# A change to a kernel

A Trainium2 kernel in raw Bass. Each change is traced through the code before it is run; then its result is given, and at the end why.

## The inputs

From the reference program:

~~~python
D_MODEL = 1024
BATCH = 1
SEQ = 512
DEPTH = 2
HEAD_DIM = 128
MIX = D_MODEL // 2
GM_CHUNK = 128
GM_HEADS = MIX // HEAD_DIM
S5_GROUP = 16
S5_GROUPS = MIX // S5_GROUP
S5_STATE = 64
S5_DT_MIN = 1e-3
S5_DT_MAX = 1e-1
ML_HEADS = MIX // HEAD_DIM
ML_CHUNK = 128
CONV_W = 4
MB_HEADS = MIX // HEAD_DIM
MB_BLOCK = 256
MB_TOPK = 3
MB_QBLOCK = 16
ROPE_THETA = 10000.0
N_MEM = 256
XA_HEADS = 4
XA_HEAD_DIM = D_MODEL // XA_HEADS
XA_DIM = XA_HEADS * XA_HEAD_DIM
N_GROUPS = 4
EXP_PER_GROUP = 4
N_EXPERTS = N_GROUPS * EXP_PER_GROUP
EXP_FF = D_MODEL // 4
EXP_TOPK = 2
EPS = 1e-6
N_EVEN = (DEPTH + 1) // 2
N_ODD = DEPTH // 2
EVEN_IN = 3 * MIX
ODD_IN = 7 * MIX + 2 * ML_HEADS
kernel_name = 'hybrid_gmlp_s5_mlstm_moba_hmoe'
_gather_blocks = jax.vmap(jax.vmap(lambda blocks, ids: blocks[ids]))
~~~

The reference program's inputs, by name, type and shape:

~~~text
x: float32 [1, 512, 1024]
mem: float32 [1, 256, 1024]
mem_norm_g: float32 [1024]
w_mem_kv: float32 [1024, 2048]
norm_mix_g: float32 [2, 1024]
norm_xa_g: float32 [2, 1024]
norm_ffn_g: float32 [2, 1024]
xa_wq: float32 [2, 1024, 1024]
xa_wo: float32 [2, 1024, 1024]
xa_qn_g: float32 [2, 256]
xa_kn_g: float32 [2, 256]
moe_w_grp: float32 [2, 1024, 4]
moe_b_grp: float32 [2, 4]
moe_w_exp: float32 [2, 1024, 16]
moe_b_exp: float32 [2, 16]
moe_w1: float32 [2, 16, 1024, 256]
moe_w3: float32 [2, 16, 1024, 256]
moe_w2: float32 [2, 16, 256, 1024]
ev_w_in: float32 [1, 1024, 1536]
ev_w_out: float32 [1, 1024, 1024]
gm_ws: float32 [1, 4, 128, 128]
gm_bs: float32 [1, 4, 128]
gm_ln_g: float32 [1, 512]
s5_lam_re: float32 [1, 32, 64]
s5_lam_im: float32 [1, 32, 64]
s5_b_re: float32 [1, 32, 64, 16]
s5_b_im: float32 [1, 32, 64, 16]
s5_c_re: float32 [1, 32, 16, 64]
s5_c_im: float32 [1, 32, 16, 64]
s5_d: float32 [1, 512]
s5_log_step: float32 [1, 32]
s5_w_glu: float32 [1, 512, 512]
s5_b_glu: float32 [1, 512]
od_w_in: float32 [1, 1024, 3592]
od_w_out: float32 [1, 1024, 1024]
ml_conv_w: float32 [1, 4, 1024]
ml_conv_b: float32 [1, 1024]
ml_b_if: float32 [1, 8]
ml_hn_g: float32 [1, 512]
mb_qn_g: float32 [1, 128]
mb_kn_g: float32 [1, 128]
~~~

## The kernel

This version passes the check below. Parts that the changes do not touch are left out, as marked.

~~~python
from contextlib import ExitStack
import concourse.bass as bass
import numpy as np
from concourse import mybir
F32 = mybir.dt.float32
F32R = mybir.dt.float32r
I32 = mybir.dt.int32
U32 = mybir.dt.uint32
ACT = mybir.ActivationFunctionType
ALU = mybir.AluOpType
AX = mybir.AxisListType
P = 128
# ... lines 13 to 15 left out
EPS = 1e-6
UPTO = "all"
STAGES = ["mix0", "xa0", "moe0", "mix1", "xa1", "all"]
def uses_of_banks(layers):
# ... lines 20 to 23 left out
    def moe(l):
        return [(f"ffn_norm{l}", 8), (f"route{l}", 1), (f"rank{l}", 1), (f"idx{l}", 1)]
# ... lines 26 to 28 left out
    steps += [("mix_norm1", 8), ("dq", 4), ("if", 1), ("dk", 4), ("ifT", 2), ("qk", 8), ("col", 1),
              ("v", 4), ("og", 4), ("dv", 4), ("dT", 8), ("mlh0", 5), ("mlh1", 5), ("num0", 4), ("mlh2", 5), ("mlh3", 5),
              ("num1", 4), ("ms0", 4), ("ms1", 4), ("mp0", 4), ("ms2", 4), ("mp1", 4), ("ms3", 4), ("mp2", 4),
              ("mp3", 4), ("ycT", 4), ("out1", 8)]
    steps += attention(1) + moe(1)
    first, n = {}, 0
    for name, k in steps:
        first[name] = n
        n += k
    return first
def program(nc, A, out):
    T, D = A["x"].shape[1:]
    MIX = D // 2
    TT, KT = T // P, D // P
    NM = A["mem"].shape[1]
    MT = NM // P
    H, HD = 4, 128
# ... lines 46 to 49 left out
    NE, FF = A["moe_w1"].shape[1], A["moe_w1"].shape[3]
    NX = T // P - 1
    NI = NE + 2 * T // P
    XA_SCALE = float(XD) ** -0.5
    HD_SCALE = float(HD) ** -0.5
    first = uses_of_banks(2)
    RING = 4
    ctx = ExitStack()
    with ctx:
# ... lines 59 to 70 left out
        E = {i: sb(f"E{i}", [P, 4096]) for i in (0, 1, 2, 4)}
        E5 = sb("E5", [P, G * (LC + 1) * GI])
        E[3] = sb("E3", [P, 4096])
        h = sb("h", [P, TT, D])
        W = [sb(f"W{i}", [P, KT, 512]) for i in range(2)]
        whi = [sb(f"whi{i}", [P, 512], F32R) for i in range(RING)]
        wlo = [sb(f"wlo{i}", [P, 512], F32R) for i in range(RING)]
# ... lines 78 to 81 left out
        after = sb("after", [P, P])
        before = sb("before", [P, P])
# ... lines 84 to 108 left out
        pos = sb("pos", [P, 2, 4], U32)
        itemi = sb("itemi", [P, 8], U32)
        gate = sb("gate", [P, 2, 4])
        slots = sb("slots", [P, NI], U32)
        idx = sb("idx", [P, 2], U32)
        xs = [nc.dram_tensor(f"xs{l}", [T, D], F32).ap() for l in range(2)]
        ybuf = [nc.dram_tensor(f"ybuf{l}", [NI * P, D], F32).ap() for l in range(2)]
# ... lines 116 to 122 stand in the diff
        idx_ready pool_waited xg_in0 xg_in1 xt_filled xt_ready hid_filled silu_ready hid_ready ht_filled ht_ready
        y_filled0 y_filled1 y_ready0 y_ready1 y_stored0 y_stored1 y_gathered0 y_gathered1 y_gathered2 y_gathered3
        h_half h_combined""".split()
        M = [{n: sem(f"{n}_{l}") for n in per_layer} for l in range(2)]
        block = ctx.enter_context(nc.Block())
        def bank(u):
            return banks[u % 8]
# ... lines 130 to 134 left out
        def await_filled(eng, u):
            eng.wait_ge(filled[u % 8], u // 8 + 1)
        def evac(ins, u):
            ins.then_inc(evacuated[u % 8], 1)
        def taken(eng, u):
            eng.wait_ge(evacuated[u % 8], u // 8 + 1)
        def taken_all(eng, name, n):
            for u in range(first[name] + max(0, n - 8), first[name] + n):
                taken(eng, u)
# ... lines 144 to 168 left out
        def panel(name, src, last):
            pnum[name] = len(panels)
            panels.append((src, last))
# ... lines 172 to 178 left out
        for l in range(2):
            if l == 1:
                q0 = 4 * MIX + 8
                for n, (s, k, c) in enumerate((("dq", 3, q0), ("dk", 3, q0 + 512), ("qk", 3, 0), ("qk", 7, 512),
                                               ("v", 3, 1024), ("og", 3, 1536), ("dv", 3, q0 + 1024))):
                    panel(f"od{n}", w_od[:, :, c:c + 512], first[s] + k)
                for n in range(2):
                    panel(f"out1{n}", w_odo[:, :, n * 512:(n + 1) * 512], first["out1"] + 4 * n + 3)
# ... lines 187 to 197 left out
        split_panels = [f"{w}0{n}" for w in ("wq", "wo") for n in range(2)] + [f"od{n}" for n in range(7)] + \
# ... lines 199 to 201 left out
        def await_ring(eng, s_):
            i, k = divmod(s_ - RING, KT)
# ... lines 204 to 208 left out
        two_parts = [first["xa_norm0"] + k for k in range(8)] + [first["o0"] + k for k in range(8)] + \
                    [first["mix_norm1"] + k for k in range(8)] + [first[f"mp{n}"] + 3 for n in range(4)] + \
                    [first["ycT"] + k for k in range(4)] + [first["xa_norm1"] + k for k in range(8)] + \
# ... lines 212 to 217 left out
        def v3(buf, a, lo=0, hi=None):
            hi = buf.shape[1] if hi is None else hi
            return buf[:, lo:hi].rearrange("p (a b) -> p a b", a=a)
# ... lines 221 to 242 left out
        SO = v3(E5, 4, 2112, 2112 + 2048)
# ... lines 244 to 249 left out
        hh = v3(E[1], 4, 0, 2048)
        hsq = v3(E[1], 4, 2048, 4096)
# ... lines 252 to 288 left out
        for lo in (0, NS):
# ... lines 290 to 292 left out
        for lo, b1, b2, c1, c2 in ((0, "s5_b_re", "s5_b_im", "s5_c_re", "s5_c_im"),
                                   (NS, "s5_b_im", "s5_b_re", "s5_c_im", "s5_c_re")):
# ... lines 295 to 314 left out
        xlo = {"q": v3(E4r, KT), "o": v3(E1r, KT), "od": v3(E2r, KT), "out1": v3(E5r, KT, 0, KT * T)}
        xhi, ohi = v3(xTr, KT), v3(E0r, KT)
# ... lines 317 to 327 left out
        lngain, hngain = E[4][:, 3584:4096], sm[:, 0:512]
# ... lines 329 to 331 left out
        dsq, dstd, drec = st[:, 132:164], st[:, 164:196], st[:, 196:228]
# ... lines 333 to 354 left out
        def _(sp):
# ... lines 356 to 360 left out
            def experts(l):
# ... lines 362 to 375 left out
                sp.wait_ge(S["spare_rows"], 16 * 2 * (NI - NE) * P // NM)
# ... lines 377 to 380 left out
                last_pair = sp.value_load(tab[0:1, 60:61], min_val=NE // 2 - 1, max_val=NI // 2 - 1)
# ... lines 382 to 399 left out
            for lo in (0, NS):
                sp.dma_start(B2[lo:lo + NS], B1[NS - lo:2 * NS - lo]).then_inc(S["s5_b2"], 16)
            for dst, src in small:
                sp.dma_start(dst, src, allow_slow_non_contiguous=True).then_inc(S["small_in"], 16)
            sp.dma_start(wsN, A["gm_ws"][0].rearrange("h t s -> t h s")).then_inc(S["wide_in"], 16)
            for p in range(2, len(panels)):
# ... lines 406 to 415 left out
                if p + 1 == {0: pnum["out01"] + 1, 1: pnum["wo01"] + 1, 3: pnum["out11"] + 1, 4: pnum["wo11"] + 1}.get(stage):
# ... lines 417 to 427 left out
        def _(pool):
            p_ = Chain(pool, "p_step")
            def select(t, base, pattern, mult, op, fill):
                p_(pool.affine_select(out=t, in_=t, compare_op=op, fill=fill, base=base, pattern=pattern,
# ... lines 432 to 434 left out
            for t, value in ((ident, 0.0), (perm, 0.0), (after, 0.0), (before, 0.0), (strict, 1.0), (ones, 1.0),
                             (halfpi, TWO_PI / 4), (sgn, 1.0), (nsgn, -1.0)):
                p_(pool.memset(t[:], value))
# ... lines 438 to 445 left out
            p_(pool.iota(iot[:], pattern=[[1, P]], base=0, channel_multiplier=0))
            p_(pool.iota(toki[:], pattern=[[0, 2], [P, TT]], base=0, channel_multiplier=1))
            p_(pool.tensor_copy(tokf[:], toki[:]))
            p_(pool.tensor_copy(iof[:], iot[:]))
            pool.sem_inc(S["consts_ready"], 1)
            pool.memset(E[0][:], 0.0).then_inc(S["zeros_ready"], 1)
            taken(pool, first["ws"])
            wsv = v3(wsT, 4)
            p_(pool.affine_select(out=wsv, in_=wsv, compare_op=ALU.is_ge, fill=0.0, base=0, pattern=[[0, 4], [1, P]],
                                  channel_multiplier=-1), "ws_masked")
            await_filled(pool, first["mixed"] + 3)
            p_(pool.memset(headsel, 0.0))
            p_(pool.affine_select(out=headsel, in_=headsel, compare_op=ALU.not_equal, fill=1.0, base=0,
                                  pattern=[[-1, 4], [0, P]], channel_multiplier=1), "ws_masked")
            def experts(l):
# ... lines 461 to 464 left out
                def gather(q, par):
                    if not isinstance(q, int):
                        wait_alone(m["xt_filled"], q * 4 + (2 * par - 2))
                    pool.tensor_copy(idx[:, par:par + 1], slots[:, bass.ds(q * 2 + par, 1)]).then_inc(m["idx_ready"], 1)
                    wait_alone(m["idx_ready"], q * 2 + (par + 1))
                    pool.indirect_dma_start(xg[par], None, xs[l],
                                            bass.IndirectOffsetOnAxis(ap=idx[:, par:par + 1], axis=0))\
                        .then_inc(m[f"xg_in{par}"], 16)
                pool.wait_ge(m["slots_ready"], 1)
# ... lines 474 to 477 left out
                last_pair = pool.value_load(tab[0:1, 60:61], min_val=NE // 2 - 1, max_val=NI // 2 - 1)
# ... lines 479 to 481 left out
                pool.wait_ge(m["pos_ready"], 1)
# ... lines 483 to 485 left out
                    for j in range(2):
                        pool.indirect_dma_start(Yg[j][:, t, :], None, ybuf[l],
                                                bass.IndirectOffsetOnAxis(ap=pos[:, j, t:t + 1], axis=0))\
                            .then_inc(m[f"y_gathered{t}"], 16)
            taken_all(pool, "kv1", 6)
            for l in range(2):
# ... lines 492 to 500 stand in the diff
                                           ALU.subtract).then_inc(S["w_lo"], 1)
            if stage >= 1:
                low_parts("wq00", "wq01", "wo00", "wo01")
# ... lines 504 to 510 stand in the diff
                experts(1)
        NORMS = {"mem": 0, "mix_norm0": 1, "xa_norm0": 2, "ffn_norm0": 3, "mix_norm1": 4, "xa_norm1": 5, "ffn_norm1": 6}
        @block.tensor
        def _(pe):
            def transpose_gain_norm(name):
                u0 = first[name]
# ... lines 517 to 525 left out
            def tokens_gemm(name, panel_names, lhsT, kt, order=None):
                u = first[name]
                for pn in panel_names:
                    panel_in(pe, pn)
                    for t in range(TT):
                        claim(pe, u)
                        for k in range(kt):
                            ins = pe.matmul(bank(u)[:, :], lhsT(k, t), slot(pn)[:, k, :], start=(k == 0),
                                            stop=(k == kt - 1))
                        fill(ins, u)
                        u += 1
            def split_gemm(u, panel_name, hi, lo, x_ready=None, weights_first=False):
                for t in range(TT):
                    claim(pe, u + t)
                for k in range(KT):
                    s_ = step(panel_name, k)
                    if x_ready:
                        taken(pe, x_ready(k))
                    pe.wait_ge(S["w_lo"], s_ + 1)
                    wh, wl = whi[s_ % RING], wlo[s_ % RING]
                    xh, xl = hi[:, k, :], lo[:, k, :]
                    for t in range(TT):
                        c = slice(t * P, (t + 1) * P)
                        if weights_first:
                            passes = ((wh[:, c], xh), (wh[:, c], xl), (wl[:, c], xh))
                        else:
                            passes = ((xh[:, c], wh[:, :]), (xh[:, c], wl[:, :]), (xl[:, c], wh[:, :]))
                        for n, (a, b) in enumerate(passes):
                            ins = pe.matmul(bank(u + t)[:, :], a, b, start=(k == 0 and n == 0),
                                            stop=(k == KT - 1 and n == 2))
                        if k == KT - 1:
                            fill(ins, u + t)
                    if k < KT - 1:
                        ins.then_inc(S["w_used"], 1)
# ... lines 560 to 579 left out
            taken_all(pe, "memT", 4)
# ... lines 581 to 628 left out
            taken_all(pe, "mix_norm0", 8)
# ... lines 630 to 640 left out
            pe.wait_ge(S["wide_in"], 16)
# ... lines 642 to 651 left out
            taken_all(pe, "mixed", 4)
# ... lines 653 to 658 left out
            taken_all(pe, "s5u", 4)
# ... lines 660 to 666 left out
            taken_all(pe, "uj", 8)
# ... lines 668 to 674 left out
            taken_all(pe, "ucT", 4)
            taken_all(pe, "bT", 8)
# ... lines 677 to 771 left out
            def experts(l):
# ... lines 773 to 849 left out
                last_pair = pe.value_load(tab[0:1, 60:61], min_val=NE // 2 - 1, max_val=NI // 2 - 1)
# ... lines 851 to 865 left out
            split_gemm(first["dq"], "od0", xhi, xlo["od"], lambda k: first["mix_norm1"] + k)
            u = first["if"]
            claim(pe, u)
            for t in range(TT):
                for n, x_ in enumerate((xhi, xlo["od"])):
# ... lines 871 to 874 left out
            split_gemm(first["dk"], "od1", xhi, xlo["od"])
            taken(pe, first["if"])
# ... lines 877 to 882 left out
            for n in range(2):
                split_gemm(first["qk"] + 4 * n, f"od{2 + n}", xhi, xlo["od"], weights_first=True)
            u = first["col"]
            claim(pe, u)
            pe.wait_ge(S["ml_rows"], 1)
# ... lines 888 to 892 left out
            split_gemm(first["v"], "od4", xhi, xlo["od"])
            split_gemm(first["og"], "od5", xhi, xlo["od"])
            split_gemm(first["dv"], "od6", xhi, xlo["od"])
            pe.wait_ge(S["d_norm"], 1)
# ... lines 897 to 904 left out
            pe.wait_ge(S["qk_ready"], 8)
            taken_all(pe, "v", 4)
            for n in range(H):
# ... lines 908 to 917 left out
                for t in range(TT):
                    u = first[f"num{n // 2}"] + t
                    claim(pe, u)
                    for n2 in (n - 1, n):
                        for s_ in range(t + 1):
                            taken(pe, first[f"mlh{n2}"] + 1 + s_)
# ... lines 924 to 927 left out
            taken_all(pe, "dT", 8)
# ... lines 929 to 934 left out
            def moba_out(n):
                pe.wait_ge(S["mo_probs"], 4 * (n + 1))
                for b, ks in enumerate(((0,), (1, 3), (2,))):
                    u = first[f"mp{n}"] + b
# ... lines 939 to 945 left out
                u = first[f"mp{n}"] + 3
                claim(pe, u)
                for b in range(3):
                    taken(pe, first[f"mp{n}"] + b)
# ... lines 950 to 957 left out
            moba_out(H - 1)
            pe.wait_ge(S["hh_ready"], 1)
            for n in range(4):
                u = first["ycT"] + n
                claim(pe, u)
                for t in range(TT):
                    ins = pe.transpose(bank(u)[:, t * P:(t + 1) * P], hh[:, t, n * P:(n + 1) * P], ident[:])
                fill(ins, u)
            for n in range(2):
                split_gemm(first["out1"] + 4 * n, f"out1{n}", xhi, xlo["out1"],
                           lambda k: first["ycT"] + k if k < 4 else first[f"mp{k - 4}"] + 3)
            if stage == 3:
                return
            attention(1)
            if stage == 4:
                return
            experts(1)
        @block.scalar
        def _(act):
            a_ = Chain(act, "a_step")
            def h_is_ready(name, t):
                before_ = {"xa_norm0": "out0", "ffn_norm0": "wo0", "xa_norm1": "out1", "ffn_norm1": "wo1"}
# ... lines 980 to 983 left out
                else:
                    taken(act, first[before_[name]] + 4 + t)
# ... lines 986 to 988 left out
            def weights(name, k0, k1):
                p = pnum[name]
                act.wait_ge(landed[p % 2], 16 * (p // 2 + 1))
                for k in range(k0, k1):
                    s_ = step(name, k)
                    await_ring(act, s_)
                    act.activation(whi[s_ % RING][:, :], slot(name)[:, k, :], ACT.Copy).then_inc(S["w_hi"], 1)
            def weights_between(a, b):
                weights(a, RING, KT)
                if b:
                    weights(b, 0, RING)
# ... lines 1000 to 1012 left out
            def root(name):
                n = NORMS[name]
                act.wait_ge(S["mean_ready"], n + 1)
                act.activation(std[:, n, :], ssq[:, n, :], ACT.Sqrt).then_inc(S["std_ready"], 1)
            def norm(name, between=None):
                if name != "mix_norm0":
                    table(ACT.Sqrt)
# ... lines 1020 to 1024 left out
                gain, lo = {"mix": ("norm_mix_g", 0), "xa_": ("norm_xa_g", 0), "ffn": ("norm_ffn_g", 0)}[name[0:3]]
                lo = 8 * int(name[-1])
                if first[name] in two_parts:
                    for k in range(KT):
                        high_part(first[name] + k, xhi[:, k, :], col(gain, lo + k))
                    return
                for k in range(0, KT, 2):
                    u = first[name] + k
                    await_filled(act, u)
                    evac(act.activation(xT[:, k, :], bank(u)[:, :], ACT.Copy, scale=col(gain, lo + k)), u)
            def copies(name, n0, n1, dst, step=1):
                for n in range(n0, n1, step):
                    u = first[name] + n
                    await_filled(act, u)
                    evac(act.activation(dst(n), bank(u)[:, :], ACT.Copy), u)
# ... lines 1040 to 1046 left out
            act.activation(std[:, 0, 0:MT], ssq[:, 0, 0:MT], ACT.Sqrt).then_inc(S["std_ready"], 1)
# ... lines 1048 to 1062 left out
            taken(act, first["kv1"] + 1)
# ... lines 1064 to 1067 left out
            act.wait_ge(S["hmean_ready"], 1)
            act.activation(xnm[:, 0:8], xmx[:, 0:8], ACT.Sqrt).then_inc(S["hstd_ready"], 1)
            for n in range(8):
# ... lines 1071 to 1074 left out
                evac(act.activation(E[1][:, 512 * n:512 * n + 512], bank(u)[:, :], ACT.Copy), u)
            for n in range(8):
                u = first["w"] + n
                await_filled(act, u)
                evac(act.activation(E[3][0:GI, 512 * n:512 * n + 512], bank(u)[0:GI, :], ACT.Copy), u)
# ... lines 1080 to 1083 left out
            for n in range(4):
                u = first["memKT"] + n
                await_filled(act, u)
                evac(act.activation(memKT[:, 2 * n:2 * n + 2, :].rearrange("p a b -> p (a b)"), bank(u)[:, :], ACT.Copy), u)
# ... lines 1088 to 1091 left out
            for n in range(8):
# ... lines 1093 to 1095 left out
                evac(act.activation(dst, bank(u)[:, :], ACT.Gelu_apprx_tanh), u)
# ... lines 1097 to 1101 left out
            act.activation(xrec, xsum, ACT.Sqrt).then_inc(S["ln_sq"], 1)
# ... lines 1103 to 1114 left out
            for n in range(4):
                u = first["yT"] + n
                await_filled(act, u)
                evac(act.activation(yT[:, n, :].rearrange("p (c j) -> p j c", j=LC),
                                    bank(u)[:, :].rearrange("p (j c) -> p j c", j=LC), ACT.Copy), u)
            for n in range(4):
                u = first["glu"] + n
                await_filled(act, u)
                evac(act.activation(sg[:, n, :], bank(u)[:, :], ACT.Sigmoid, bias=col("s5_b_glu", n)), u)
            if stage == 0:
                return
            def head_squares(l, half):
                for t in range(TT):
                    taken(act, first[f"q{l}"] + 4 * half + t)
                    for n in range(2 * half, 2 * half + 2):
                        a_(act.activation(junk[:, 0:XD], qtok[:, t, n * XD:(n + 1) * XD], ACT.Square,
                                          accum_out=dsq[:, 4 * t + n:4 * t + n + 1]), "hd_sq")
            def attention(l):
                norm(f"xa_norm{l}", lambda: weights(f"wq{l}0", 0, RING))
# ... lines 1134 to 1138 left out
                for k in range(0, KT, 2):
                    u = first[f"qT{l}"] + k
                    await_filled(act, u)
                    evac(act.activation(qT[:, k, :], bank(u)[:, :], ACT.Copy, scale=g2[:, 2 * l:2 * l + 1]), u)
                head_squares(l, 1)
                act.wait_ge(S["hmean_ready"], (2, 5)[l])
                act.activation(dstd[:, 0:16], dsq[:, 0:16], ACT.Sqrt).then_inc(S["hstd_ready"], 1)
                table(ACT.Exp)
                for t in range(TT):
                    for hp in range(2):
                        u = first[f"sc{l}"] + 2 * t + hp
                        act.wait_ge(S["max_ready"], (0, 24)[l] + 2 * t + hp + 1)
                        for n in range(2):
                            c = 4 * t + 2 * hp + n
                            ins = act.activation(prob[:, t, 2 * hp + n, :], bank(u)[:, n * NM:(n + 1) * NM], ACT.Exp,
                                                 bias=xnm[:, c:c + 1], scale=drec[:, c:c + 1], accum_out=xsum[:, c:c + 1])
                        evac(ins, u)
# ... lines 1156 to 1160 left out
            def experts(l):
# ... lines 1162 to 1182 left out
                last_pair = act.value_load(tab[0:1, 60:61], min_val=NE // 2 - 1, max_val=NI // 2 - 1)
# ... lines 1184 to 1192 left out
            norm("mix_norm1", lambda: weights("od0", 0, RING))
            act.dma_start(hngain, A["ml_hn_g"][0].partition_broadcast(P)).then_inc(S["wide_in"], 16)
# ... lines 1195 to 1201 left out
            act.wait_ge(S["hmean_ready"], 3)
            act.activation(dstd, dsq, ACT.Sqrt).then_inc(S["hstd_ready"], 1)
            def taps(c0, c1):
                for ct in range(c0, c1):
                    u = first["qk"] + ct
                    await_filled(act, u)
                    act.activation(QKT[:, ct, :], bank(u)[:, :], ACT.Identity, bias=col("ml_conv_b", ct),
                                   scale=col("ml_conv_w", 24 + ct)).then_inc(S["conv_in"], 1)
            taps(0, 4)
            act.wait_ge(S["ml_args"], 1)
            a_(act.activation(erow, lrow, ACT.Exp, scale=-1.0), "ml_act")
            a_(act.activation(lrow, erow, ACT.Ln, bias=ones[0:4, 0:1]), "ml_act")
            weights_between("od3", "od4")
            act.wait_ge(S["ml_args"], 2)
            act.activation(enrow, enrow, ACT.Exp, scale=-1.0).then_inc(S["ml_rows"], 1)
            taps(4, 8)
            weights_between("od4", "od5")
            for ct in range(8):
                taken(act, first["qk"] + ct)
                act.activation(QKT[:, ct, :], QKT[:, ct, :], ACT.Silu).then_inc(S["qk_ready"], 1)
            for n in range(TT):
                u = first["v"] + n
                await_filled(act, u)
                evac(act.activation(VML[:, n, :, 0:P], bank(u)[:, :].rearrange("p (h d) -> p h d", h=4), ACT.Copy), u)
            weights_between("od5", "od6")
            for n in range(TT):
                u = first["og"] + n
                await_filled(act, u)
                evac(act.activation(SO[:, n, :], bank(u)[:, :], ACT.Sigmoid), u)
            weights_between("od6", "out10")
            copies("dv", 0, 4, lambda n: Dv[:, n, :])
            copies("dT", 0, 8, lambda n: (qdT if n < 4 else kdT)[:, n % 4, :], 2)
            taken(act, first["col"])
            for n in range(H):
                u = first[f"mlh{n}"]
                act.wait_ge(S["diag_ready"], n + 1)
                for s_ in range(TT):
                    i = 4 * n + s_
                    if i >= 2:
                        taken(act, first[f"mlh{(i - 2) // 4}"] + 1 + (i - 2) % 4)
                    d = dts(i)
                    bias = mlc[:, 4 * s_ + n:4 * s_ + n + 1]
                    if s_ < 3:
                        ins = act.activation(d[:, P:T - P * s_], bank(u)[:, P * (s_ + 1):T], ACT.Exp, bias=bias)
                        if s_ == 2:
# ... lines 1247 to 1254 stand in the diff
                    act.wait_ge(S["max_ready"], 8 + 4 * n + t + 1)
                    if n >= 2:
                        for b in range(3):
                            await_filled(act, first[f"mp{n - 2}"] + b)
                    c = 4 * n + t
                    evac(act.activation(pm(n, t), bank(u)[:, 0:P * (t + 1)], ACT.Exp, bias=xnm[:, c:c + 1],
                                        scale=HD_SCALE, accum_out=xsum[:, c:c + 1]), u)
            def moba_turn(n):
                for b, o in ((0, 0), (2, 1024)):
                    u = first[f"mp{n}"] + b
                    w = (512, 512, 256)[b]
                    await_filled(act, u)
                    evac(act.activation(E[4][:, (n % 2) * 1280 + o:(n % 2) * 1280 + o + w], bank(u)[:, 0:w], ACT.Copy), u)
                high_part(first[f"mp{n}"] + 3, xhi[:, 4 + n, :])
# ... lines 1269 to 1274 stand in the diff
                high_part(first["ycT"] + n, xhi[:, n, :])
            weights_between("out10", "out11")
            weights_between("out11", None)
            if stage == 3:
                return
            attention(1)
            if stage == 4:
# ... lines 1282 to 1284 left out
        def _(dve):
            v = Chain(dve, "d_step")
            tt, ts, stt = dve.tensor_tensor, dve.tensor_scalar, dve.scalar_tensor_tensor
            def bc(ap, shape):
                return ap.broadcast_to(shape)
            def last(ap, n):
                return ap.unsqueeze(len(ap.shape)).broadcast_to(list(ap.shape) + [n])
            def mid(ap, n):
                return ap.unsqueeze(1).broadcast_to([ap.shape[0], n] + list(ap.shape[1:]))
            def rstd_of(sq, std_, rec, width, s_in, s_out):
                v(ts(sq, sq, 1.0 / width, EPS, ALU.mult, ALU.add), s_in)
                dve.wait_ge(S[s_out], v.n[s_in])
                v(dve.reciprocal(rec, std_))
            def low_part(u, hi, lo, scale=1.0):
                dve.wait_ge(S["x_hi"], two_parts.index(u) + 1)
                evac(stt(lo, bank(u)[:, :], scale, hi.bitcast(F32), ALU.mult, ALU.subtract), u)
            def rstd_of_tokens(name):
                n = NORMS[name]
                dve.wait_ge(S["stat_ready"], 2 + 4 * n)
                rstd_of(ssq[:, n, :], std[:, n, :], rstd[:, n, :], D, "mean_ready", "std_ready")
            def norm(name):
# ... lines 1306 to 1309 left out
                for t in range(TT):
                    ts(dst[:, t, :], h[:, t, :], rstd[:, n, t:t + 1], None, ALU.mult).then_inc(S["xn_ready"], 1)
                gain = {"mix": "norm_mix_g", "xa_": "norm_xa_g", "ffn": "norm_ffn_g"}[name[0:3]]
                lo = 8 * int(name[-1])
                if first[name] in two_parts:
                    for k in range(KT):
                        low_part(first[name] + k, xhi[:, k, :], xlo["od" if name == "mix_norm1" else "q"][:, k, :],
                                 col(gain, lo + k))
                    return
                for k in range(1, KT, 2):
                    u = first[name] + k
                    await_filled(dve, u)
                    evac(ts(xT[:, k, :], bank(u)[:, :], col(gain, lo + k), None, ALU.mult), u)
            def copies(name, n0, n1, dst, step=1):
                for n in range(n0, n1, step):
                    u = first[name] + n
                    await_filled(dve, u)
                    evac(dve.tensor_copy(dst(n), bank(u)[:, :]), u)
            def add_to_h(name):
                for n in range(2):
                    for t in range(TT):
# ... lines 1331 to 1333 left out
                        evac(tt(hs, bank(u)[:, :], hs, ALU.add), u)
# ... lines 1335 to 1339 left out
            evac(dve.tensor_copy(cols[:, 0:NROWS], bank(u)[:, 0:NROWS]), u)
            dve.wait_ge(S["stat_ready"], 2)
            rstd_of(ssq[:, 0, 0:MT], std[:, 0, 0:MT], rstd[:, 0, 0:MT], D, "mean_ready", "std_ready")
            for t in range(MT):
                ts(memtok[:, t, :], memtok[:, t, :], rstd[:, 0, t:t + 1], None, ALU.mult).then_inc(S["xn_ready"], 1)
            taken(dve, u)
            for k in range(0, KT, 2):
                u = first["memT"] + k // 2
                await_filled(dve, u)
                v(ts(memnT[:, k, :], bank(u)[:, 0:NM], col("mem_norm_g", k), None, ALU.mult))
                evac(ts(memnT[:, k + 1, :], bank(u)[:, NM:2 * NM], col("mem_norm_g", k + 1), None, ALU.mult), u)
# ... lines 1351 to 1357 left out
            v(ts(turn, th, 1.0 / (2.0 * np.pi), None, ALU.mult))
            def fraction(x, tmp):
                v(ts(tmp, x, ROUND, ROUND, ALU.add, ALU.subtract))
                v(tt(x, x, tmp, ALU.subtract))
            fraction(turn, n1)
            v(ts(t8, turn, float(LC), None, ALU.mult))
            fraction(t8, n1)
            K9 = mid(iof[:, 0:LC + 1], G)
            v(tt(mag, last(are, LC + 1), K9, ALU.mult), "s5_args")
            v(tt(Li, last(turn, LC + 1), K9, ALU.mult))
            fraction(Li, Lt)
            v(stt(Lr, Li, -1.0, Li, ALU.mult, ALU.max))
            v(tt(s5sin, last(t8, NC), mid(iof[:, 0:NC], G), ALU.mult))
# ... lines 1371 to 1377 left out
            v(ts(nr, lr1, -1.0, None, ALU.add))
# ... lines 1379 to 1381 left out
            v(dve.reciprocal(th, n1))
# ... lines 1383 to 1388 left out
            v(ts(B2, B2, nsgn[:, 0:1], None, ALU.mult))
            for n, (c, sc) in enumerate(((C1, sgn[:, 0:1]), (C2, -1.0))):
                u = first["ct"] + n
                await_filled(dve, u)
                evac(ts(c, bank(u)[:, :].rearrange("p (g i) -> p g i", g=G), sc, None, ALU.mult), u)
                taken(dve, u)
            tA, tB = v3(E[4], G, 0, 512), v3(E[4], G, 512, 1024)
            def combine(dst, p, a, q, b, op=ALU.add):
                tt(tA, last(p, GI), a, ALU.mult)
                v(tt(tB, last(q, GI), b, ALU.mult))
# ... lines 1399 to 1404 left out
            dve.nop().then_inc(S["s5_bb"], 1)
            for k in range(LC + 1):
                combine(s5PP[:, :, k, :], Lr[:, :, k], C1, Li[:, :, k], C2)
            dve.nop().then_inc(S["s5_pp"], 1)
# ... lines 1409 to 1432 left out
            tt(Gv, Gv, mid(lngain, 4), ALU.mult).then_inc(S["vh_ready"], 1)
# ... lines 1434 to 1437 left out
            for n in range(H):
# ... lines 1439 to 1441 left out
                evac(stt(g, bank(u)[:, :].rearrange("p (c d) -> p c d", c=4), gbs[:, n:n + 1], g, ALU.add, ALU.mult), u)
            for j in range(LC):
                u = first["uj"] + j
                await_filled(dve, u)
                evac(dve.tensor_copy(U[:, :, j, :], bank(u)[0:NC, :].rearrange("c (g i) -> c g i", g=G)), u)
            dve.wait_ge(S["s5_sin"], 4)
            for n in range(4):
                u = first["Vsw"] + n
                await_filled(dve, u)
                evac(tt(Vs[:, 8 * n:8 * n + 8, :], bank(u)[:, :].rearrange("p (g c) -> p g c", g=8),
                        s5sin[:, 8 * n:8 * n + 8, :], ALU.mult), u)
            taken_all(dve, "Vsw", 4)
# ... lines 1454 to 1456 left out
            v(dve.tensor_copy(rho, last(rho8, NC)))
# ... lines 1458 to 1462 left out
            for n in range(4):
# ... lines 1464 to 1466 left out
                evac(tt(Sc[:, r, 1:NC], Vc[:, r, 0:NC - 1],
                        bank(u)[:, :].rearrange("p (g c) -> p g c", g=8)[:, :, 0:NC - 1], ALU.subtract), u)
            taken_all(dve, "Xp", 4)
            dve.nop().then_inc(S["s5_x"], 1)
            for n in range(4):
                taken(dve, first["glu"] + n)
                tt(xT[:, 4 + n, :], sg[:, n, :], yT[:, n, :], ALU.mult).then_inc(S["ya_ready"], 1)
            add_to_h("out0")
            def attention(l):
                norm(f"xa_norm{l}")
                for k in range(1, KT, 2):
                    u = first[f"qT{l}"] + k
                    await_filled(dve, u)
                    evac(ts(qT[:, k, :], bank(u)[:, :], g2[:, 2 * l + 1:2 * l + 2], None, ALU.mult), u)
                dve.wait_ge(S["hd_sq"], 8 + 16 * l + 16)
                rstd_of(dsq[:, 0:16], dstd[:, 0:16], drec[:, 0:16], XD, "hmean_ready", "hstd_ready")
                v(ts(drec[:, 0:16], drec[:, 0:16], XA_SCALE, None, ALU.mult))
                def maxima(n):
                    u = first[f"sc{l}"] + n
                    await_filled(dve, u)
                    v(dve.tensor_reduce(xmx[:, 2 * n:2 * n + 2], bank(u)[:, :].rearrange("p (a m) -> p a m", a=2),
                                        AX.X, ALU.max))
                    v(stt(xnm[:, 2 * n:2 * n + 2], xmx[:, 2 * n:2 * n + 2], -1.0, drec[:, 2 * n:2 * n + 2], ALU.mult,
                          ALU.mult), "max_ready")
                def normalise(n):
                    taken(dve, first[f"sc{l}"] + n)
                    v(dve.reciprocal(xrec[:, 2 * n:2 * n + 2], xsum[:, 2 * n:2 * n + 2]))
                    for a in range(2):
                        p_ = prob[:, n // 2, 2 * (n % 2) + a, :]
                        ins = ts(p_, p_, xrec[:, 2 * n + a:2 * n + a + 1], None, ALU.mult)
# ... lines 1497 to 1503 left out
                for n in range(8):
                    low_part(first[f"o{l}"] + n, ohi[:, n, :], xlo["o"][:, n, :])
                add_to_h(f"wo{l}")
            def first_max(x, mx, eq, onehot):
                v(dve.tensor_reduce(mx, x, AX.X, ALU.max))
                v(tt(eq, x, last(mx, 4), ALU.is_equal))
                v(tt(eq, eq, mid(rev4, 4), ALU.mult))
                v(dve.tensor_reduce(posf[:, 0:4], eq, AX.X, ALU.max))
                v(tt(onehot, eq, last(posf[:, 0:4], 4), ALU.is_equal))
            def experts(l):
                m = M[l]
                norm(f"ffn_norm{l}")
                v(ts(rev4, iof[:, 0:4], -1.0, 4.0, ALU.mult, ALU.add))
                v(ts(full, iof[:, 0:NX], float(P), float(P), ALU.mult, ALU.add))
                v(ts(base, iof[:, 0:NE], float(P), None, ALU.mult))
# ... lines 1519 to 1522 left out
                evac(tt(lg, bank(u)[:, 0:80].rearrange("p (t n) -> p t n", t=4), mid(rbias[:, l, :], 4), ALU.add), u)
                taken(dve, u)
                gl = lg[:, :, 0:4]
                first_max(gl, gmax, geq, gf)
                v(tt(gsub, gl, last(gmax, 4), ALU.subtract))
                dve.nop().then_inc(m["gate_args"], 1)
                el = lg[:, :, 4:20].rearrange("p t (g e) -> p t g e", g=4)
                s16 = sel16.rearrange("p t (g e) -> p t g e", g=4)
                v(tt(s16, el, last(gf, 4), ALU.mult))
                v(dve.tensor_reduce(sel, sel16.rearrange("p t (g e) -> p t e g", g=4), AX.X, ALU.add))
# ... lines 1533 to 1536 left out
                dve.nop().then_inc(m["gate_args"], 1)
                for mm, f in zip(M12, (f1, f2)):
                    v(tt(mm.rearrange("p t (g e) -> p t g e", g=4), last(gf, 4),
                         f.unsqueeze(2).broadcast_to([P, 4, 4, 4]), ALU.mult))
                tt(msum, M12[0], M12[1], ALU.add).then_inc(m["msum_ready"], 1)
                dve.wait_ge(m["gate_exp"], 2)
                v(dve.tensor_reduce(gs, gexp, AX.X, ALU.add))
                v(dve.reciprocal(gp, gs))
                v(ts(gs, dexp, 1.0, None, ALU.add))
                v(dve.reciprocal(gmax, gs))
# ... lines 1547 to 1550 left out
                evac(dve.tensor_copy(rank[:, :], bank(u)[:, 0:5 * NE]), u)
                taken(dve, u)
                R, cnt = rank[:, 0:4 * NE].rearrange("p (t e) -> p t e", t=4), rank[:, 4 * NE:5 * NE]
                v(tt(c3(more), last(cnt, NX), mid(full, NE), ALU.is_gt))
                v(dve.tensor_tensor_scan(cum, more, zero, 0.0, ALU.add, ALU.add))
                v(tt(xbase, c3(cum)[:, :, 0], c3(more)[:, :, 0], ALU.subtract))
                v(ts(xbase, xbase, float(P), float((NE - 1) * P), ALU.mult, ALU.add))
                v(tt(base, base, xbase, ALU.subtract))
                v(ts(RB, R, float(P), None, ALU.is_lt))
                v(tt(RB, RB, mid(base, 4), ALU.mult))
                v(tt(RB, RB, R, ALU.add))
                v(tt(RB, RB, mid(xbase, 4), ALU.add))
                for j in range(2):
                    v(tt(sel16, M12[j], RB, ALU.mult))
                    v(dve.tensor_reduce(posf[:, 4 * j:4 * j + 4], sel16, AX.X, ALU.add))
                v(dve.tensor_copy(pos[:, :, :], posf.rearrange("p (j t) -> p j t", j=2)))
                posw = pos[:, :, :].rearrange("p j t -> p (j t)")
                v(ts(itemi[:, :], posw, P.bit_length() - 1, None, ALU.logical_shift_right))
                v(dve.tensor_copy(itemf, itemi[:, :]))
                v(stt(slotf, itemf, -float(P), posf, ALU.mult, ALU.add))
# ... lines 1571 to 1588 stand in the diff
                v(ts(half_, iof[0:1, 0:4], 2.0, 1.0, ALU.mult, ALU.add))
                v(tt(half_, cum[0:1, NE * NX - 1:NE * NX].broadcast_to([1, 4]), half_, ALU.is_ge))
                v(dve.tensor_reduce(tabf[:, 60:61], half_, AX.X, ALU.add))
                v(ts(tabf[:, 60:61], tabf[:, 60:61], float(NE // 2 - 1), None, ALU.add))
                v(dve.tensor_copy(tab[0:1, :], tabf))
                dve.nop().then_inc(m["table_ready"], 1)
                ga = vec["norm_ffn_g"][0] + 8 * l
                def turn(q, par):
                    for b in range(2):
                        dve.wait_ge(m["xt_filled"], q * 4 + (2 * par + b + 1))
                        tt(xgT[par][:, 4 * b:4 * b + 4, :], banks[b][:, :].rearrange("p (k t) -> p k t", k=4),
                           last(cols[:, ga + 4 * b:ga + 4 * b + 4], P), ALU.mult).then_inc(m["xt_ready"], 1)
# ... lines 1601 to 1614 left out
                last_pair = dve.value_load(tab[0:1, 60:61], min_val=NE // 2 - 1, max_val=NI // 2 - 1)
# ... lines 1616 to 1630 left out
            def finish():
                dve.nop().then_inc(S["final"], 4)
            if stage == 0:
                taken_all(dve, "out0", 8)
# ... lines 1635 to 1637 left out
            if stage == 1:
                taken_all(dve, "wo0", 8)
# ... lines 1640 to 1650 left out
            evac(tt(ifg, bank(u)[:, 0:32].rearrange("p (t n) -> p t n", t=4), mid(ifb[:, :], 4), ALU.add), u)
            taken_all(dve, "dq", 4)
            taken_all(dve, "dk", 4)
            dve.wait_ge(S["rope_in"], 16 * len(rope_loads))
            for n, d in enumerate((E[1][:, 0:2048], E[1][:, 2048:4096])):
                v(tt(E[4][:, 0:2048], d, d, ALU.mult))
                v(dve.tensor_reduce(dsq[:, 16 * n:16 * n + 16], v3(E[4], 16, 0, 2048), AX.X, ALU.add))
            rstd_of(dsq, dstd, drec, HD, "hmean_ready", "hstd_ready")
            def rotate(n):
                d = E[1][:, 2048 * n:2048 * n + 2048]
                dd = v3(d, 16)
                v(tt(dd, dd, last(drec[:, 16 * n:16 * n + 16], P), ALU.mult))
                v(tt(dd, dd, mid(dgain[n], 16), ALU.mult))
                x4 = d.rearrange("p (t h d) -> p t h d", t=4, h=4)
                x1, x2 = x4[:, :, :, 0:64], x4[:, :, :, 64:128]
                ca = ropec.unsqueeze(2).broadcast_to([P, 4, 4, 64])
                sa = ropes.unsqueeze(2).broadcast_to([P, 4, 4, 64])
# ... lines 1668 to 1674 left out
            def convolve(c0, c1):
                for ct in range(c0, c1):
                    u = first["qk"] + ct
                    dve.wait_ge(S["conv_in"], ct + 1)
# ... lines 1679 to 1683 left out
                    evac(ins, u)
            for n, r in enumerate((Irow, Frow)):
                u = first["ifT"] + n
                await_filled(dve, u)
                evac(dve.tensor_copy(r, bank(u)[0:4, :]), u)
                taken(dve, u)
            v(stt(lrow, Frow, -1.0, Frow, ALU.mult, ALU.max), "ml_args")
            v(ts(Frow, Frow, 0.0, None, ALU.min))
            convolve(0, 4)
            dve.wait_ge(S["ml_act"], 2)
# ... lines 1694 to 1698 left out
            v(ts(nMrow, Mrow, -1.0, None, ALU.mult))
            v(tt(enrow, Brow, Mrow, ALU.add), "ml_args")
# ... lines 1701 to 1704 left out
            evac(dve.tensor_copy(mlc, bank(u)[:, 0:32]), u)
            taken(dve, u)
            rotate(1)
            dve.nop().then_inc(S["d_norm"], 1)
            copies("dT", 1, 8, lambda n: (qdT if n < 4 else kdT)[:, n % 4, :], 2)
            for n in range(H):
                u = first[f"mlh{n}"]
                await_filled(dve, u)
                if n:
                    dve.wait_ge(S["dt_ready"], 4 * n)
                v(tt(v3(sdiag, 4), bank(u)[:, :].rearrange("p (s t) -> p s t", s=4), mid(after[:], 4), ALU.add),
                  "diag_ready")
                if n == 2:
                    for t in range(TT):
                        await_filled(dve, first["num0"] + t)
                for s_ in range(TT):
                    u = first[f"mlh{n}"] + 1 + s_
                    await_filled(dve, u)
                    dve.wait_ge(S["dt_ready"], 4 * n + s_ + 1)
                    evac(stt(wts(n, s_), bank(u)[:, 0:T - P * s_], HD_SCALE, dts(4 * n + s_)[:, 0:T - P * s_],
# ... lines 1725 to 1727 left out
                for t in range(TT):
                    u = first[f"num{n // 2}"] + t
                    await_filled(dve, u)
                    b = bank(u)[:, :].rearrange("p (a c) -> p a c", a=2)
                    dn = st[:, 228:230]
                    v(stt(dn, b[:, :, P], -1.0, mlc[:, 16 + 4 * t + n - 1:16 + 4 * t + n + 1], ALU.mult, ALU.max))
                    v(tt(dn, b[:, :, P], dn, ALU.max))
                    v(dve.reciprocal(st[:, 230:232], dn))
                    for a in range(2):
# ... lines 1737 to 1751 stand in the diff
                    await_filled(dve, u)
                    c = 4 * n + t
                    v(tt(bank(u)[:, P * t:P * (t + 1)], bank(u)[:, P * t:P * (t + 1)], before[:], ALU.add))
                    v(dve.tensor_reduce(xmx[:, c:c + 1], bank(u)[:, 0:P * (t + 1)], AX.X, ALU.max))
                    v(ts(xnm[:, c:c + 1], xmx[:, c:c + 1], -HD_SCALE, None, ALU.mult), "max_ready")
            def moba_probs(n):
                for t in range(TT):
                    taken(dve, first[f"ms{n}"] + t)
                    c = 4 * n + t
                    v(dve.reciprocal(xrec[:, c:c + 1], xsum[:, c:c + 1]))
                    ts(pm(n, t), pm(n, t), xrec[:, c:c + 1], None, ALU.mult).then_inc(S["mo_probs"], 1)
            def moba_turn(n):
                u = first[f"mp{n}"] + 1
                await_filled(dve, u)
                o = (n % 2) * 1280 + 512
                evac(dve.tensor_copy(E[4][:, o:o + 512], bank(u)[:, :]), u)
                low_part(first[f"mp{n}"] + 3, xhi[:, 4 + n, :], xlo["out1"][:, 4 + n, :])
# ... lines 1769 to 1775 stand in the diff
            for n in range(4):
                low_part(first["ycT"] + n, xhi[:, n, :], xlo["out1"][:, n, :])
            add_to_h("out1")
            if stage == 3:
                taken_all(dve, "out1", 8)
                finish()
                return
            attention(1)
            if stage == 4:
                taken_all(dve, "wo1", 8)
                finish()
# ... lines 1787 to 1813 left out
~~~

## The check

Each version is built for the chip and then run in the instruction-level simulator with its race detector on. The run must end, and the outputs must be finite and agree with the reference within bounds. A version can fail by a data race, a semaphore race, a deadlock, NaN or inf, wrong values, a read of memory that it has not written, or a refusal by the build. The simulator fills memory that was never written with NaN and refuses most reads of bytes that still belong to an earlier tile.

## Change 1, to the kernel above

~~~diff
--- before.py
+++ after.py
@@ -116,7 +116,7 @@
         names = """x_in rows_in small_in lngain_in s5_in lam_in zeros_ready s5_b2 consts_ready wide_in rope_in mem_in panel0 panel1 x_hi w_hi w_lo w_used
         stat_ready hmean_ready hstd_ready mean_ready std_ready xn_ready s5_args s5_exp s5_sin s5_bb s5_pp s5_w s5_t memk_norm
         ln_mean ln_sq vh_ready ws_masked s5_scan s5_x ya_ready hd_sq max_ready probs mo_probs
-        a_step d_step p_step qk_ready d_norm ml_args ml_act ml_rows diag_ready dt_ready conv_in hh_ready rows_ready
+        a_step d_step p_step qk_ready d_norm ml_args ml_act ml_rows diag_ready dt_ready conv_in hh_sq hh_rstd hh_ready rows_ready
         spare_rows final""".split()
         S = {n: sem(n) for n in names}
         per_layer = """xs_stored onehots_ready slots_ready table_ready gate_args gate_exp pos_ready msum_ready w13a w13b w2a w2b
@@ -492,9 +492,9 @@
                 for n in range(NE * P // NM, NI * P // NM):
                     pool.dma_start(ybuf[l][n * NM:(n + 1) * NM, :].rearrange("(k p) d -> p k d", p=P), memV[:, :, :])\
                         .then_inc(S["spare_rows"], 16)
-            def low_parts(*names):
+            def low_parts(*names, k0=0, k1=KT):
                 for name in names:
-                    for k in range(KT):
+                    for k in range(k0, k1):
                         s_ = step(name, k)
                         pool.wait_ge(S["w_hi"], s_ + 1)
                         pool.tensor_tensor(wlo[s_ % RING][:, :], slot(name)[:, k, :], whi[s_ % RING][:, :].bitcast(F32),
@@ -504,7 +504,20 @@
             if stage >= 2:
                 experts(0)
             if stage >= 3:
-                low_parts(*[f"od{n}" for n in range(7)], "out10", "out11")
+                low_parts(*[f"od{n}" for n in range(7)])
+                taken_all(pool, "og", 4)
+                pool.wait_ge(S["wide_in"], 32)
+                p_(pool.tensor_tensor(SO, SO, hngain.unsqueeze(1).broadcast_to([P, TT, MIX]), ALU.mult))
+                low_parts("out10", k1=RING)
+                taken_all(pool, "num0", 4)
+                taken_all(pool, "num1", 4)
+                p_(pool.tensor_tensor(hsq, hh, hh, ALU.mult), "hh_sq")
+                pool.wait_ge(S["hh_rstd"], 1)
+                h16 = E[1][:, 0:2048].rearrange("p (n d) -> p n d", n=16)
+                p_(pool.tensor_tensor(h16, h16, drec[:, 0:16].unsqueeze(2).broadcast_to([P, 16, P]), ALU.mult))
+                p_(pool.tensor_tensor(hh, hh, SO, ALU.mult), "hh_ready")
+                low_parts("out10", k0=RING)
+                low_parts("out11")
             if stage >= 4:
                 low_parts("wq10", "wq11", "wo10", "wo11")
             if stage >= 5:
@@ -1247,8 +1260,6 @@
                             evac(ins, u)
                     act.activation(d[:, 0:P], sdiag[:, P * s_:P * (s_ + 1)], ACT.Exp, bias=bias)\
                        .then_inc(S["dt_ready"], 1)
-            act.wait_ge(S["hmean_ready"], 4)
-            act.activation(dstd[:, 0:16], dsq[:, 0:16], ACT.Sqrt).then_inc(S["hstd_ready"], 1)
             def moba_exp(n):
                 for t in range(TT):
                     u = first[f"ms{n}"] + t
@@ -1269,6 +1280,9 @@
             moba_exp(0)
             for n in range(1, H):
                 moba_exp(n)
+                if n == 1:
+                    act.wait_ge(S["hmean_ready"], 4)
+                    act.activation(dstd[:, 0:16], dsq[:, 0:16], ACT.Sqrt).then_inc(S["hstd_ready"], 1)
                 moba_turn(n - 1)
             moba_turn(H - 1)
             for n in range(4):
@@ -1571,18 +1585,18 @@
                 v(tt(slot1h, mid(iof[:, :], 8), last(slotf, P), ALU.is_equal))
                 v(tt(item1h, mid(iof[:, 0:NI], 8), last(itemf, NI), ALU.is_equal))
                 tt(item1h, item1h, last(tokf[:, :], NI), ALU.mult).then_inc(m["onehots_ready"], 1)
+                u = first[f"idx{l}"]
+                await_filled(dve, u)
+                evac(dve.tensor_copy(slots[:, :], bank(u)[:, 0:NI]), u)
+                taken(dve, u)
+                dve.nop().then_inc(m["slots_ready"], 1)
+                dve.nop().then_inc(m["pos_ready"], 1)
                 v(dve.tensor_copy(c3(epx), last(iof[0:1, 0:NE], NX)))
                 v(ts(nth, iof[0:1, 0:8], 1.0, None, ALU.add))
                 b1, b2 = v3(big1, 8), v3(big2, 8)
                 v(tt(b1, mid(cum[0:1, :], 8), last(nth, NE * NX), ALU.is_equal))
                 v(tt(b1, b1, mid(more[0:1, :], 8), ALU.mult))
                 v(tt(b2, b1, mid(epx, 8), ALU.mult))
-                u = first[f"idx{l}"]
-                await_filled(dve, u)
-                evac(dve.tensor_copy(slots[:, :], bank(u)[:, 0:NI]), u)
-                taken(dve, u)
-                dve.nop().then_inc(m["slots_ready"], 1)
-                dve.nop().then_inc(m["pos_ready"], 1)
                 v(dve.memset(tabf, 0.0))
                 v(dve.tensor_copy(tabf[:, 0:NE], iof[0:1, 0:NE]))
                 v(dve.tensor_reduce(tabf[:, NE:NE + 8], b2, AX.X, ALU.add))
@@ -1737,15 +1751,6 @@
                         ins = ts(hh[:, t, (n - 1 + a) * P:(n + a) * P], b[:, a, 0:P], st[:, 230 + a:231 + a], None, ALU.mult)
                     evac(ins, u)
                     taken(dve, u)
-            h16 = E[1][:, 0:2048].rearrange("p (n d) -> p n d", n=16)
-            v(tt(E[1][:, 2048:4096], E[1][:, 0:2048], E[1][:, 0:2048], ALU.mult))
-            v(dve.tensor_reduce(dsq[:, 0:16], v3(E[1], 16, 2048, 4096), AX.X, ALU.add))
-            rstd_of(dsq[:, 0:16], dstd[:, 0:16], drec[:, 0:16], HD, "hmean_ready", "hstd_ready")
-            v(tt(h16, h16, last(drec[:, 0:16], P), ALU.mult))
-            dve.wait_ge(S["wide_in"], 32)
-            v(tt(hh, hh, mid(hngain, 4), ALU.mult))
-            taken_all(dve, "og", 4)
-            v(tt(hh, hh, SO, ALU.mult), "hh_ready")
             def moba_max(n):
                 for t in range(TT):
                     u = first[f"ms{n}"] + t
@@ -1769,7 +1774,14 @@
             moba_max(0)
             for n in range(1, H):
                 moba_probs(n - 1)
+                if n == 2:
+                    dve.wait_ge(S["hstd_ready"], 4)
+                    dve.reciprocal(drec[:, 0:16], dstd[:, 0:16]).then_inc(S["hh_rstd"], 1)
                 moba_max(n)
+                if n == 1:
+                    dve.wait_ge(S["hh_sq"], 1)
+                    v(dve.tensor_reduce(dsq[:, 0:16], v3(E[1], 16, 2048, 4096), AX.X, ALU.add))
+                    v(ts(dsq[:, 0:16], dsq[:, 0:16], 1.0 / HD, EPS, ALU.mult, ALU.add), "hmean_ready")
                 moba_turn(n - 1)
             moba_probs(H - 1)
             moba_turn(H - 1)
~~~

### Trace

1. Hunks in order.
   - Names: adds semaphores `hh_sq` and `hh_rstd`.
   - Pool `low_parts`: gains `k0`, `k1`.
   - Pool, stage >= 3: after od0..od6, multiplies `SO` by `hngain`; does out10 k 0..3; squares `hh` into `hsq`; waits for `hh_rstd`; scales `h16`; multiplies `hh` by `SO` with `hh_ready`; then does the remaining low parts.
   - ACT: the fourth head Sqrt moves from before the moba code to after `moba_exp(1)`.
   - DVE experts: `slots` evacuation, `slots_ready` and `pos_ready` move ahead of the `big1`/`big2` work.
   - DVE: the head-norm block after the num loop goes. With it go the `wide_in` 32 wait, `taken_all(dve, "og", 4)` and the wait on `hstd_ready`.
   - DVE moba loop: at n=1, after `moba_max(1)`, the reduce and `hmean_ready`; at n=2, after `moba_probs(1)`, the reciprocal and `hh_rstd`.

2. Semaphore space. The shared list grows from 58 to 60 names. The printed per-layer names and the eight pairs of bank semaphores come on top. With these the count is 146, below the 256 on the core, of which some are reserved. Two more names pose no visible problem.

3. Operand legality on Pool. `hh`, `hsq`, `SO`, `hngain` and `drec` are views of `E[1]`, `E5`, `sm` and `st`. None is used as a PSUM bank. The Trainium skill (GPSIMD Engine Reference) says this engine has no PSUM access, and none of the new operands needs it. Shapes: `SO` is [128,4,512] and `hngain` broadcasts to [P, TT, MIX], the same. `h16` is 16 x 128 with `drec[:, 0:16]` spread over P. All are legal.

4. Does the `SO` gain multiply have its inputs? `taken_all(pool, "og", 4)` covers the four ACT Sigmoid evacuations into `SO`. `wide_in` reaches 32 from the `wsN` load and the `hngain` load, 16 each, so 32 means both have landed. These replace the two waits removed from DVE.

5. Does `hsq` see finished `hh`? DVE writes `hh[:, t, ...]` with two `ts` per unit and evacuates on the second. Pool takes num0 and num1, all eight units, so all of `hh` is written. A `p_` with "hh_sq" gives 1, and DVE waits `hh_sq` >= 1 before reducing `E[1]` 2048:4096. `v(ts(...), "hmean_ready")` makes the fourth `hmean_ready` increment, after memK, attention 0 and the dq/dk one. ACT waits for 4, as before. DVE waits `hstd_ready` 4, then writes `drec` with `hh_rstd`. Pool waits for 1 before reading it. The counts agree.

6. Can this cycle? Pool reaches `hsq` after out10 k 0..3. The matching high parts come from ACT's `weights_between("od6", "out10")`, long before moba. DVE at n=1 finishes `moba_max(1)`, then waits for `hh_sq`. ACT finishes `moba_exp(1)`, then waits for `hmean_ready` 4, which DVE gives without needing ACT's turn. ACT then runs `moba_turn(0)`, which supplies the `x_hi` that DVE's `low_part` wants. DVE at n=2 waits for `hstd_ready` 4, already issued by then. PE's `moba_out` calls precede its wait for `hh_ready`, and out1 steps from k 4 come later still. No cycle appears in the printed lines.

7. Experts hunk. The moved block waits on `first[f"idx{l}"]`, fed by `onehots_ready`, which is incremented before it. `slots` is written before `slots_ready`, with `taken(dve, u)` between. Can the earlier gathers hit `big1` or `big2`? The old order already read `b2` after `slots_ready`, in `tensor_reduce(tabf[:, NE:NE + 8], b2, ...)`. The layout of `xg`, `big1` and `epx` is left out, so nothing further is claimed. The table still gets `table_ready` after `tab` is written.

8. Does anything else own the bytes of `SO` now that its last read is late? `SO = v3(E5, 4, 2112, 2112 + 2048)`: E5 columns 2112..4159, row t at 2112 + 512t. A later user is `xlo["out1"] = v3(E5r, KT, 0, KT * T)`, with KT = 8 and T = 512: columns 0..4095, part k at 512k. The definition of `E5r` is left out, but the printed use casts `E4r`, `E1r`, `E2r` and `E5r` as the F32R forms of the same buffers, for matmul operands. DVE's `moba_turn(n)` writes `xlo["out1"][:, 4 + n, :]`:
   - n=0: columns 2048..2559, covering `SO` row 0, columns 0..447.
   - n=1: columns 2560..3071, covering `SO` row 0, columns 448..511, and row 1, columns 0..447.
   - n=2: 3072..3583; n=3: 3584..4095.

   Before the change, DVE did `v(tt(hh, hh, SO, ALU.mult), "hh_ready")` ahead of the moba loop, so program order with its chained wait kept `SO` alive until read.

9. Run the new order for the first write. At n=1 DVE runs `moba_probs(0)`, `moba_max(1)`, the `hh_sq` wait, the reduce, then `moba_turn(0)`. Pool's gain write to `SO` precedes `hh_sq`, so that pair is ordered. But Pool's `hh * SO` needs `hh_rstd`, which DVE issues only at n=2, after `moba_turn(0)`. So the final multiply always reads low parts of head 0's moba output in place of 448 gate columns of token tile 0. These values are finite and wrong on every schedule.

10. The second write. At n=2: `moba_probs(1)`, reciprocal with `hh_rstd`, `moba_max(2)`, then `moba_turn(1)` writing 2560..3071. Pool after `hh_rstd` runs the `h16` multiply, then reads all of `SO`. Does any wait put Pool's read before that write? `moba_turn(1)` waits for `filled` of mp1+1 and for `x_hi`, which ACT raises after `filled` of mp1+3. PE fills those from `mo_probs` and evacuations of the mp units; ACT's `high_part` needs the PE fill. None of these reads `hh_ready`, whose printed waiter is PE after `moba_out(H - 1)`. In the other direction, Pool waits on nothing DVE issues after `hh_rstd`. The read and the write are unordered. `moba_turn(2)` and `moba_turn(3)` repeat this on later columns.

11. Remaining: `pm` and the other moba buffers are left out, so whether one shares `E[1]` 2048:4096 with the delayed `hsq` stays open. `hh_ready` is incremented once, and PE waits for 1 before ycT, so that transpose is ordered.

12. Weighing. The liveness of `SO` is broken in two ways: a deterministic overwrite by `moba_turn(0)`, and an unordered pair between Pool's `hh * SO` read and DVE's `moba_turn(1)` write to E5 2560..3071. The overwrite would show only when the outputs are compared at the end. The unordered pair exists on every schedule and would be met by the race detector during the run. The forecast is a data race on E5, with wrong values behind it.

Verdict before the run: it fails with a data race (chance of passing: 4 in 100).

### Result

The version read memory that it had not written, or went out of bounds.

~~~text
RuntimeError: Attempt to read data for sbuf tensor E5 (id: 17) accessed memory that's potentially conflicting with
  - E5r (line 68, 
~~~

## Trying a fix

Step 9 found it: the refused read of `E5` is Pool's `hh * SO`, and the conflicting `E5r` bytes are columns 2048..2559, which `moba_turn(0)` writes before `hh_rstd` can release that read. Step 10 names the later overlaps. The message is cut after line 68.

~~~diff
--- before.py
+++ after.py
@@ -512,9 +512,9 @@
                 taken_all(pool, "num0", 4)
                 taken_all(pool, "num1", 4)
-                p_(pool.tensor_tensor(hsq, hh, hh, ALU.mult), "hh_sq")
+                p_(pool.tensor_tensor(hsq, hh, hh, ALU.mult))
+                p_(pool.tensor_tensor(hh, hh, SO, ALU.mult), "hh_sq")
                 pool.wait_ge(S["hh_rstd"], 1)
                 h16 = E[1][:, 0:2048].rearrange("p (n d) -> p n d", n=16)
-                p_(pool.tensor_tensor(h16, h16, drec[:, 0:16].unsqueeze(2).broadcast_to([P, 16, P]), ALU.mult))
-                p_(pool.tensor_tensor(hh, hh, SO, ALU.mult), "hh_ready")
+                p_(pool.tensor_tensor(h16, h16, drec[:, 0:16].unsqueeze(2).broadcast_to([P, 16, P]), ALU.mult), "hh_ready")
                 low_parts("out10", k0=RING)
                 low_parts("out11")
~~~

The squares still use the ungated `hh`. The gate product then signals `hh_sq`, for which DVE waits before `moba_turn(0)`, so the last read of `SO` precedes every printed low-part write to `E5r`. `hh_sq` and `hh_ready` each still rise once. Reordering the factors changes only rounding, and no wait is added. The left-out `Chain` and `pm` layout, or a fault beyond the first stop, remain the risk. Chance of passing: 85 in 100.

The patched version passed the check.

The run confirms that `SO` is read before its bytes change hands; it does not test the reordering apart from the rest of change 1, and the patched version was not run on a chip. The patch cures the fault and keeps the head norm's squares and multiplications on Pool; the reduce and the reciprocal stay on DVE. DVE's reduce needs only the squares, yet now also awaits the gate product. By the code, a separate semaphore, awaited just before `moba_turn(0)`, would also do (not run).

## Why change 1 failed

The deciding rule is the check's own: the simulator refuses most reads of bytes that another tensor has taken over, this one included. In the passing kernel, DVE's `v(tt(hh, hh, SO, ALU.mult), "hh_ready")` stood before the moba loop, so DVE's own order kept the gates until they were read.

By the code a chip would be harmed too: the bytes are shared, so low parts would be multiplied in as gates (not run).

The trace in hindsight. Steps 8 and 9 reach the cause, and the 448 columns recount correctly. Step 12 went wrong: the overwrite "would show only when the outputs are compared at the end". It assumed that the simulator lets an aliased read through, although the check text says that it "refuses most reads of bytes that still belong to an earlier tile".

Step 9's "finite and wrong" describes the stored bytes, not how this check ends. Step 12 also put a merely unordered pair above an overwrite that step 9 had shown to come first on every schedule. The refusal of that read should have led.

Step 10's second fault is sound by the code, though the message does not show it. The patched version does not have it: the gate product signals `hh_sq`, which DVE awaits before `moba_turn(0)`, and `moba_turn(1)` comes later still in DVE's program. The semaphore count of 58 to 60 and the `hmean_ready` count of 4 hold.

To carry over. When a change moves the last read of a buffer later or to another engine, check every write through an alias of those bytes that used to follow the read. If such a write goes through another tensor, as `E5r` is to `E5`, and is ordered before the read, rank the simulator's refusal of the read above wrong values or a possible race.
